# A change to a kernel

A Trainium2 kernel in Tile. Each change is traced through the code before it is run; then its result is given, and at the end why.

## The inputs

From the reference program:

~~~python
D_MODEL = 1024
BATCH = 1
SEQ = 512
DEPTH = 2
HEAD_DIM = 64
N_SLOTS = 8
DILATED_GROUPS = ((128, 1), (512, 4), (2048, 16))
N_GROUPS = len(DILATED_GROUPS)
HALF_SPAN = 64
BLK = 64
ATT_WIDTH = N_SLOTS * HEAD_DIM
QKV_WIDTH = N_GROUPS * 3 * ATT_WIDTH
ALIBI_MAX = 8.0
POOL_WINDOWS = (2, 4, 8, 16)
POOL_GROUP = 128
POOL_WIDTH = len(POOL_WINDOWS) * POOL_GROUP
IN_WIDTH = QKV_WIDTH + POOL_WIDTH + 2 * D_MODEL
D_FF = -(-8 * D_MODEL // (3 * 256)) * 256
ALPHA = (2 * DEPTH) ** 0.25
BETA = (8 * DEPTH) ** -0.25
LN_EPS = 1e-5
N_MOD = 6
kernel_name = "hybrid_dilated_attn_pool_deepnorm_adaln"
_drawn_inputs = setup_inputs
def setup_inputs(seed: int = 0) -> dict:
    key = jax.random.key(seed)
    ks = jax.random.split(key, 20)
    f32 = jnp.float32
    nrm = lambda k, shape, s: jax.random.normal(k, shape, f32) * s
    L = DEPTH
    return {
        "x": nrm(ks[0], (BATCH, SEQ, D_MODEL), 1.0),
        "c": nrm(ks[1], (BATCH, D_MODEL), 1.0),
        "w_ada": nrm(ks[2], (L, D_MODEL, N_MOD * D_MODEL), 0.2 * D_MODEL ** -0.5),
        "b_ada": nrm(ks[3], (L, N_MOD * D_MODEL), 0.01),
        "w_in": nrm(ks[4], (L, D_MODEL, IN_WIDTH), D_MODEL ** -0.5),
        "w_pool_mix": nrm(ks[5], (L, len(POOL_WINDOWS), POOL_GROUP, POOL_GROUP), POOL_GROUP ** -0.5),
        "pool_scale": 1.0 + nrm(ks[6], (L, POOL_WIDTH), 0.1),
        "w_att_out": nrm(ks[7], (L, ATT_WIDTH, D_MODEL), ATT_WIDTH ** -0.5),
        "w_pool_out": nrm(ks[8], (L, POOL_WIDTH, D_MODEL), POOL_WIDTH ** -0.5),
        "w_o": nrm(ks[9], (L, D_MODEL, D_MODEL), BETA * D_MODEL ** -0.5),
        "ln1_g": 1.0 + nrm(ks[10], (L, D_MODEL), 0.05),
        "ln1_b": nrm(ks[11], (L, D_MODEL), 0.02),
        "w_ffn_in": nrm(ks[12], (L, D_MODEL, 2 * D_FF), D_MODEL ** -0.5),
        "w_ffn_out": nrm(ks[13], (L, D_FF, D_MODEL), BETA * D_FF ** -0.5),
        "ln2_g": 1.0 + nrm(ks[14], (L, D_MODEL), 0.05),
        "ln2_b": nrm(ks[15], (L, D_MODEL), 0.02),
    }
def setup_inputs(seed=0):
    import zlib
    import numpy as np
    out = dict(_drawn_inputs(seed))
    spreads = {}
    factors = {'b_ada': 6.908}
    for name, (base, spread) in spreads.items():
        noise = np.random.default_rng([zlib.crc32(name.encode()), seed]).standard_normal(out[name].shape)
        drawn = base * np.exp(spread * noise) if base else spread * noise
        out[name] = __import__('jax').numpy.asarray(drawn.astype(out[name].dtype))
    for name, factor in factors.items():
        out[name] = (out[name] * factor).astype(out[name].dtype)
    return out
~~~

## The kernel

This version passes the check below. Parts that the changes do not touch are left out, as marked.

~~~python
import math
from contextlib import ExitStack
import numpy as np
import concourse.bacc as bacc
import concourse.bass as bass
import concourse.tile as tile
from concourse import mybir
from concourse._compat import with_exitstack
from concourse.bass_utils import run_bass_kernel_spmd
F32 = mybir.dt.float32
F32R = mybir.dt.float32r
AF = mybir.ActivationFunctionType
ALU = mybir.AluOpType
D = 1024
S = 512
L = 2
HD = 64
NH = 8
NG = 3
RATES = (1, 4, 16)
SPAN = 64
ATT = NH * HD
WINDOWS = (2, 4, 8, 16)
DFF = 2816
P = 128
KD = D // P
KF = DFF // P
NT = S // P
ALPHA = (2 * L) ** 0.25
EPS = 1e-5
NEG = -1e30
NRES = 5
TAIL_MIX = "g0 c0 a1 c0 c0 b1 c1 a2 c0 c0 c1 c0 c1 b2 c2 a3 c1 c1 h c2 h c1 c2 h h b3 c3 h h y c2 c2 c3 c2 c3 y c3 c3 c3"
TAIL_FFN = "g0 h h c0 h g1 c0 h c1 c0 c1 g2 c0 c0 c2 g3 h c0 c1 h h c2 h c1 c1 c3 c1 c2 c3 y y c2 c2 c3 c2 y c3 c3 c3"
TAIL_END = "g0 c0 g1 c0 c1 g2 c1 c2 e3 c2 c3 c3"
NBR = 3
NW = 8
def slope(g, h):
    return 2.0 ** (-8.0 * (8 * g + h + 1) / 24.0)
class Net:
    def __init__(self, ctx, tc, a):
        self.tc = tc
        self.nc = tc.nc
        self.a = a
        pool = lambda name, bufs, **k: ctx.enter_context(tc.tile_pool(name=name, bufs=bufs, **k))
        self.cst = pool("cst", 1)
        self.sb = pool("sb", 1)
        self.ps = pool("ps", 1, space=bass.MemoryType.PSUM)
        self.dr = pool("dr", 1, space=bass.MemoryType.DRAM)
        self.n = 0
# ... lines 51 to 56 left out
    def chunks(self):
        a, out = self.a, []
        res = lambda k: "w" if k < 4 else "g"
        for l in range(L):
            out += [(a["w_in"][l, k], res(k) if l == 0 else res(7 - k), -1) for k in range(KD)]
            out += [(a["w_in"][l, k], "w") for k in range(8, 12)]
            out += [(a["w_in"][l, k], "w") for k in range(36, 40)]
            out += [(a["w_in"][l, k], "w") for k in range(12, 36)]
            for m in range(8):
                if m % 2 == 0:
                    out.append((a["w_pool_out"][l, m // 2], "w"))
                out.append((a["w_in"][l, 48 + m], "w"))
            for m in range(8):
                if m % 2 == 0:
                    out.append((a["w_att_out"][l, m // 2], "w"))
                out.append((a["w_in"][l, 40 + m], "w"))
            out += [(a["w_o"][l, k], "w" if 3 <= k < 7 else "g", 2 * l) for k in range(KD)]
            out += [(a["w_ffn_in"][l, m], "w" if m < 4 or m >= 2 * NBR else "g", -1 if m < 2 * NBR else None) for m in range(2 * KF)]
            out += [(a["w_ffn_out"][l, k], res(k - KF + NRES) if k >= KF - NRES else "w", 2 * l + 1) for k in range(KF)]
        return out
    def prefetch(self, loads, splits, scales=None):
        n = len(self.plan)
        scales = max(splits, scales or splits)
        loads = max(loads, scales)
        info = lambda i: (self.plan[i] + (None,))[2]
        for i in range(min(n, self.pos + loads)):
            if i not in self.raws and i not in self.ready:
                self.raws[i] = self.chunk(self.plan[i][0])
        for i in range(min(n, self.pos + scales)):
            if i in self.raws and i not in self.scaled and info(i) is not None and info(i) >= 0:
                assert not self.ada
                self.scaled.add(i)
                self.nc.gpsimd.tensor_mul(self.raws[i], self.raws[i], self.gate[info(i)][0])
        for i in range(min(n, self.pos + splits)):
            if i not in self.ready:
                raw = self.raws.pop(i)
                if self.plan[i][1] == "w":
                    hi, lo = (self.t("w", [P, D], F32R, NW) for _ in range(2))
                else:
                    hi, lo = self.g([P, D], F32R), self.g([P, D], F32R)
                self.split(hi, lo, raw, info(i) == -1)
                self.ready[i] = (hi, lo)
    def weights(self, loads=7, splits=3):
        self.prefetch(max(loads, 1), max(splits, 1), loads - 1)
        w = self.ready[self.pos]
        self.ready[self.pos] = True
        self.pos += 1
        return w
    def defer(self, n, fn):
        self.later.append([n, fn])
# ... lines 107 to 119 left out
    def drain(self):
        while self.later or self.attn or self.ada:
            self.slot()
    def name(self, s):
        self.n += 1
        return f"{s}_{self.n}"
    def t(self, tag, shape, dt, bufs):
        return self.sb.tile(shape, dt, tag=tag, name=self.name(tag), bufs=bufs)
    def g(self, shape=(P, 2, S), dt=F32):
        return self.t("g", list(shape), dt, 23)
    def bank(self, tag="mm"):
        return self.ps.tile([P, S], F32, tag=tag, name=self.name(tag), bufs={"mm": 4, "s": 2, "pt": 2}[tag])
    def consts(self):
        nc, a = self.nc, self.a
        self.ident = self.cst.tile([P, P], F32, name="ident")
        self.eps = self.cst.tile([P, 1], F32, name="eps")
        self.silc = self.cst.tile([P, D], F32, name="silc")
        self.tab = self.cst.tile([P, 4, 256], F32, name="tab")
        self.qsc = self.cst.tile([P, 8], F32, name="qsc")
        self.edge = self.cst.tile([P, 4, 2, 8], F32, name="edge")
        self.bcol = self.cst.tile([P, L, 48], F32, name="bcol")
        self.pcol = self.cst.tile([P, L, 4], F32, name="pcol")
        self.mod = self.cst.tile([P, L, 48], F32, name="modc")
# ... lines 143 to 145 left out
        nc.gpsimd.dma_start(out=self.ident, in_=a["k_ident"])
        nc.gpsimd.dma_start(out=self.bcol, in_=a["b_col"])
        one = self.cst.tile([1, P], F32, name="one")
        nc.vector.memset(one, 1.0)
        nc.scalar.activation(self.row, self.row, AF.Silu)
        nc.scalar.activation(self.t("nm", [P, 1], F32, 4), self.eps, AF.Sqrt)
        self.sbank = [self.bank() for _ in range(2)]
        for hf in range(2):
            nc.tensor.matmul(self.sbank[hf], lhsT=one, rhs=self.row[:, hf * S : hf * S + S], start=True, stop=True)
        b1 = self.bcol[:, :, 0:32].rearrange("p l (k e) -> p l k e", e=2)[:, :, :, 1]
        for b in (b1, self.bcol[:, :, 32:48]):
            nc.gpsimd.tensor_scalar(b, b, 1.0, None, op0=ALU.add)
    def more_consts(self):
        nc, a = self.nc, self.a
        nc.gpsimd.dma_start(out=self.qsc, in_=a["k_qsc"])
        nc.gpsimd.dma_start(out=self.tab, in_=a["k_tab"])
        nc.gpsimd.dma_start(out=self.edge, in_=a["k_edge"])
        nc.gpsimd.dma_start(out=self.pcol, in_=a["p_col"])
    def chunk(self, src):
        raw = self.t("raw", [P, D], F32, 7)
        self.nc.sync.dma_start(out=raw, in_=src)
        return raw
    def split(self, dst_hi, dst_lo, src, pool=False):
        self.nc.scalar.copy(dst_hi, src)
        (self.nc.gpsimd if pool else self.nc.vector).tensor_sub(dst_lo, src, dst_hi.bitcast(F32))
    def ada_load(self, l, m):
        return self.chunk(self.a["w_ada"][l, m])
    def ada_part(self, l, m, raw):
        self.nc.vector.scalar_tensor_tensor(raw, raw, 1.0, self.silc, op0=ALU.mult, op1=ALU.mult, accum_out=self.mod[:, l, m : m + 1])
    def ada_bias(self, l, m, n):
        c = slice(m, m + n)
        self.nc.vector.tensor_add(self.mod[:, l, c], self.mod[:, l, c], self.bcol[:, l, c])
    def ada_run(self, lc, mc, lg, mg, out):
        nc = self.nc
        cols = [(lc, mc + i) for i in range(16)] if lc < L else []
        jobs = cols + [(lg, mg + i) for i in range(KD)]
        raws = {}
        for i in range(len(jobs) + 1):
            if i < len(jobs):
                raws[i] = self.ada_load(*jobs[i])
            if i >= 1:
                self.ada_part(*jobs[i - 1], raws.pop(i - 1))
            if i and i == len(cols):
                self.ada_bias(lc, mc, 16)
            yield
        self.ada_bias(lg, mg, KD)
        yield
        pt = self.bank("pt")
        nc.tensor.transpose(pt[0:KD, 0:P], self.mod[:, lg, mg : mg + KD], self.ident)
        gr = self.t("gr", [KD, P], F32, 1)
        nc.vector.tensor_copy(gr, pt[0:KD, 0:P])
        d = self.dr.tile([1, D], F32, tag="dg", name=self.name("dg"), bufs=2)
        nc.gpsimd.dma_start(out=d.rearrange("o (k p) -> (o k) p", k=KD), in_=gr)
        row = self.g([P, D])
        nc.gpsimd.dma_start(out=row, in_=d.broadcast_to([P, D]))
        out.append(row)
    def mm3(self, out, whi, wlo, xhi, xlo, first, last):
        mm = self.nc.tensor.matmul
        mm(out, lhsT=whi, rhs=xhi, start=first, stop=False)
        mm(out, lhsT=whi, rhs=xlo, start=False, stop=False)
        mm(out, lhsT=wlo, rhs=xhi, start=False, stop=last)
    def proj(self, out, w, x, ks, woff=0, cols=slice(None)):
        hi, lo = w
        for i, k in enumerate(ks):
            o = woff + i * P
            xk = x(k)
            self.mm3(out[:, cols], hi[:, o : o + P], lo[:, o : o + P], xk[:, 0, cols], xk[:, 1, cols], i == 0, i == len(ks) - 1)
    def rstd(self, ss, n=1):
        nc = self.nc
        r = self.t("rs", [P, n], F32, 4)
        ve = self.t("ve", [P, n], F32, 4)
        tmp = self.t("nt", [P, n], F32, 4)
        nc.scalar.activation(r, ss, AF.Sqrt, bias=self.eps, scale=1.0 / D)
        nc.vector.tensor_scalar(ve, ss, 1.0 / D, EPS, op0=ALU.mult, op1=ALU.add)
        nc.vector.reciprocal(r, r)
        if n == 1:
            nc.vector.scalar_tensor_tensor(tmp, r, ve, r, op0=ALU.mult, op1=ALU.mult)
        else:
            nc.vector.tensor_mul(tmp, r, r)
            nc.vector.tensor_mul(tmp, tmp, ve)
        nc.vector.tensor_scalar(tmp, tmp, -0.5, 1.5, op0=ALU.mult, op1=ALU.add)
        nc.vector.tensor_mul(r, r, tmp)
        return r
    def stats(self, x, sm, junk):
        nc = self.nc
        nm = self.t("nm", [P, 1], F32, 4)
        ss = self.t("ss", [P, 1], F32, 4)
        nc.vector.tensor_scalar(nm, sm, -1.0 / D, None, op0=ALU.mult)
        nc.scalar.activation(junk, x, AF.Square, bias=nm, scale=1.0, accum_out=ss)
        return nm, self.rstd(ss)
    def norm0(self, x, sm):
        nc = self.nc
        hn = self.g([P, D])
        nm, r = self.stats(x, sm, hn)
        nc.vector.tensor_mul(nm, nm, r)
        nc.scalar.activation(hn, x, AF.Identity, bias=nm, scale=r)
        return hn
    def new_h(self):
        self.hA = [self.t("h", [P, 4, 2, S], F32R, 2) for _ in range(2)]
    def h(self, k):
        return self.hA[k // 4][:, k % 4]
    def h_turn(self, hn):
        nc = self.nc
        pbs = []
        for b in range(2):
            pb = self.bank("s")
            for i in range(4):
                k = 4 * b + i
                nc.tensor.transpose(pb[:, i * P : i * P + P], hn[:, k * P : k * P + P], self.ident)
            pbs.append(pb)
        return pbs
    def first_h(self):
        nc = self.nc
        xin = self.a["x"].rearrange("(i r) d -> r i d", r=NT)
        xs = [self.g([P, D]) for _ in range(NT)]
        for t in range(NT):
            nc.sync.dma_start(out=xs[t], in_=xin[t])
        hnT = [self.g([P, 2, S]) for _ in range(4)]
        hs = [self.g([P, D]) for _ in range(NT)]
        self.araw = {}
        self.first_ada(0, 0)
        self.prefetch(1, 0)
        self.first_ada(1, 0)
        nm = self.t("nm4", [P, NT], F32, 1)
        ss = self.t("ss4", [P, NT], F32, 1)
        rs = {}
        def stat(t):
            st = self.t("bst", [P, 2, 6], F32, 2)
            mv = self.t("mv", [P, 2], F32, 2)
            for i in range(2):
                nc.vector.bn_stats(out=st[:, i, :], in_=xs[t][:, i * S : i * S + S])
            nc.vector.bn_aggr(out=mv, in_=st)
            nc.vector.tensor_scalar(nm[:, t : t + 1], mv[:, 0:1], -1.0, None, op0=ALU.mult)
            nc.vector.tensor_scalar(ss[:, t : t + 1], mv[:, 1:2], float(D), None, op0=ALU.mult)
        def stat_act(t):
            sm = self.t("sm", [P, 2], F32, 4)
            nc.scalar.activation(hs[t], xs[t], AF.Identity, accum_out=sm[:, 0:1])
            nc.scalar.activation(nm[:, t : t + 1], sm[:, 0:1], AF.Copy, scale=-1.0 / D)
            nc.scalar.activation(hs[t], xs[t], AF.Square, bias=nm[:, t : t + 1], scale=1.0, accum_out=ss[:, t : t + 1])
        def root(t):
            c = slice(t, t + 2)
            rs[t // 2] = self.rstd(ss[:, c], 2)
        def norm(t, eng):
            r = rs[t // 2][:, t % 2 : t % 2 + 1]
            eng.tensor_scalar(hs[t], xs[t], nm[:, t : t + 1], r, op0=ALU.add, op1=ALU.mult)
        def turn(t, vec):
            for b in range(2):
                pb = self.bank("pt" if b else "s")
                for i in range(4):
                    k = 4 * b + i
                    nc.tensor.transpose(pb[:, i * P : i * P + P], hs[t][:, k * P : k * P + P], self.ident)
                for i in range(2):
                    o = hnT[2 * b + i][:, :, t * P : t * P + P]
                    s = pb[:, i * 2 * P : (i + 1) * 2 * P].rearrange("p (a n) -> p a n", a=2)
                    if (i, b) in vec:
                        nc.vector.tensor_copy(o, s)
                    else:
                        nc.scalar.copy(o, s)
        def silc(hf):
            nc.scalar.copy(self.silc[:, hf * S : hf * S + S], self.sbank[hf])
        stat(0)
        stat(1)
        root(0)
        norm(0, nc.gpsimd)
        norm(1, nc.gpsimd)
        stat_act(2)
        silc(0)
# ... lines 313 to 315 left out
        norm(2, nc.vector)
        norm(3, nc.gpsimd)
        self.ada_part(0, 0, self.araw[0][0])
        turn(0, [])
        turn(1, [])
        self.prefetch(1, 1)
        self.ada_part(0, 1, self.araw[0][1])
        self.ada_bias(0, 0, 2)
        turn(2, [(0, 0), (0, 1)])
        turn(3, [(0, 0), (0, 1)])
        return hnT
    def first_ada(self, k, stage):
        if stage == 0:
            self.araw[k] = [self.ada_load(0, 2 * k + c) for c in range(2)]
        else:
            for c in range(2):
                self.ada_part(0, 2 * k + c, self.araw[k][c])
            self.ada_bias(0, 2 * k, 2)
    def first_h_tile(self, hnT, k):
        nc = self.nc
        hh = self.h(k)
        src = hnT[k // 2][:, k % 2, :]
        nc.vector.tensor_scalar(src, src, self.mod[:, 0, 2 * k + 1 : 2 * k + 2], self.mod[:, 0, 2 * k : 2 * k + 1], op0=ALU.mult, op1=ALU.add)
        self.split(hh[:, 0, :], hh[:, 1, :], src)
    def values(self, l, hnT, pend):
        nc = self.nc
        self.vb = [self.g([P, 2, S]) for _ in range(NT)]
        w, pv = {}, {}
        def part(k, p, g):
            hh, tk, c = self.h(k), slice(p * P, p * P + P), slice(g * S, g * S + S)
            mm = nc.tensor.matmul
            mm(pv[p, g], lhsT=hh[:, 0, tk], rhs=w[k][0][:, c], start=k == 0, stop=False)
            mm(pv[p, g], lhsT=hh[:, 0, tk], rhs=w[k][1][:, c], start=False, stop=False)
            mm(pv[p, g], lhsT=hh[:, 1, tk], rhs=w[k][0][:, c], start=False, stop=k == KD - 1)
        def done(p, g):
            if (p + g) % 2:
                nc.vector.tensor_copy(self.vb[p][:, g, :], pv[p, g])
            else:
                nc.scalar.copy(self.vb[p][:, g, :], pv[p, g])
        if hnT is not None:
            first = [(p, g) for g in range(2) for p in range(NT)][:7]
            for (p, g), tag in zip(first, ["mm"] * 4 + ["s"] * 2 + ["pt"]):
                pv[p, g] = self.bank(tag)
            self.first_h_tile(hnT, 0)
            self.first_ada(1, 1)
            for k in range(KD):
                w[k] = self.weights(2, 2 if k + 1 < KD else 1)
                if k + 2 < KD:
                    self.first_ada(k + 2, 0)
                for i, (p, g) in enumerate(first):
                    part(k, p, g)
                    if i == 0 and k + 1 < KD:
                        self.first_h_tile(hnT, k + 1)
                if k + 2 < KD:
                    self.first_ada(k + 2, 1)
            for p, g in first:
                done(p, g)
            rest = [(3, 1)]
        else:
            for k in range(KD):
                w[k] = self.weights(4, 1)
            rest = [(p, g) for p in range(NT) for g in range(2)]
        for p, g in rest:
            pv[p, g] = self.bank("mm" if hnT is None else "pt")
            for k in range(KD):
                part(k, p, g)
            if (p, g) == (3, 1):
                self.prefetch(4, 2)
            next(pend, None)
            done(p, g)
        self.vs = [self.g([P, 2, S]) for _ in range(3)]
        def shifted(j, vp):
            for b, tag in enumerate(("s", "pt")):
                sh = range(4) if b == 0 else range(4, 5)
                pt = self.bank(tag)
                for i, s in enumerate(sh):
                    nc.tensor.transpose(pt[:, i * P : i * P + P], vp[:, s].rearrange("d p i -> d (p i)"), self.ident)
                for i, s in enumerate(sh):
                    o = self.vs[s // 2][:, s % 2, j * P : j * P + P]
                    if i % 2:
                        nc.scalar.copy(o, pt[:, i * P : i * P + P])
                    else:
                        nc.vector.tensor_copy(o, pt[:, i * P : i * P + P])
        for j in range(4):
            self.slot()
            pb = self.bank()
            self.proj(pb, self.weights(), self.h, range(KD))
            self.defer(2, lambda j=j, vp=self.padded(pb): shifted(j, vp))
    def padded(self, pb):
        nc = self.nc
        vp = self.t("kp", [P, 5, 4, 32], F32, 2)
        src = pb.rearrange("d (p i) -> d p i", p=4)
        nc.gpsimd.memset(vp[:, 0, :, 0:16], 0.0)
        nc.gpsimd.memset(vp[:, 4, :, 16:32], 0.0)
        for p in range(4):
            mid = src[:, p, 16:112].rearrange("d (s i) -> d s i", s=3)
            if p % 2:
                nc.scalar.copy(vp[:, 1:4, p], mid)
            else:
                nc.vector.tensor_copy(vp[:, 1:4, p], mid)
        nc.scalar.copy(vp[:, 0, :, 16:32], src[:, :, 0:16])
        nc.vector.tensor_copy(vp[:, 4, :, 0:16], src[:, :, 112:128])
        return vp
    def qk(self, l, j):
# ... lines 420 to 423 left out
        dst = {"q0": self.t("q0", [P, S], F32, 2), "q1": qk1[:, 0], "k1": qk1[:, 1], "q2": qk2[:, 0], "k2": qk2[:, 1]}
        for i, nm in enumerate(("q0", "k0", "q1", "k1", "q2", "k2")):
            self.slot()
            pb = self.bank()
            self.proj(pb, self.weights(), self.h, range(KD))
            if nm == "k0":
                out[nm] = self.padded(pb)
            else:
                out[nm] = dst[nm]
                if nm[0] == "q":
                    c = j if nm == "q0" else 4 + j
                    o, i = dst[nm], pb
                    if nm == "q0":
                        o = o.rearrange("d (t p i) -> d p t i", t=4, p=4)
                        i = i.rearrange("d (p t i) -> d p t i", p=4, t=4)
                    nc.scalar.activation(o, i, AF.Copy, scale=self.qsc[:, c : c + 1])
                else:
                    nc.vector.tensor_copy(dst[nm], pb)
        return out
    def attention(self, j, x, res):
# ... lines 444 to 476 left out
        def transposes(blk):
            ptr[blk] = self.g([P, 2, S])
            for h in range(2):
                pt = self.bank("pt")
                for ti in range(2):
                    for b in range(2):
                        c = (2 * ti + b) * P
                        nc.tensor.transpose(pt[:, c : c + P], pr[blk][:, h, ti, b * P : b * P + P], self.ident)
                if h:
                    nc.vector.tensor_copy(ptr[blk][:, h], pt)
                else:
                    nc.scalar.copy(ptr[blk][:, h], pt)
        def values(blk):
            s, tt = divmod(blk, 2)
            if tt == 0:
                pvs[s] = self.bank()
            pv = pvs[s]
            for ti in range(2):
                t = 2 * tt + ti
                for b in range(2):
                    for h in range(2):
                        hd = (2 * j + h) * HD
                        c = (2 * ti + b) * P
                        rhs = ptr[blk][:, h, c : c + P]
                        if s == 0:
                            o = pv[64 * h : 64 * h + 64].rearrange("d (p i) -> d p i", p=4)[:, :, 32 * t : 32 * t + 32]
                            rhs = rhs.rearrange("k (p i) -> k p i", p=4)
                            v = self.vs[(t + b) // 2][:, (t + b) % 2, hd : hd + HD]
                        else:
                            o = pv[64 * h : 64 * h + 64, t * P : t * P + P]
                            v = self.vb[t][:, b, hd : hd + HD]
                        nc.tensor.matmul(o, lhsT=v, rhs=rhs, start=b == 0, stop=b == 1)
        def exchange():
            d1 = self.dr.tile([4, 4, 32, 4], F32, tag="d1", name=self.name("d1"), bufs=2)
            sv = sta.rearrange("q t h e -> q t (h e)")
            for p in range(4):
                nc.gpsimd.dma_start(out=d1[p].rearrange("t i e -> i t e"), in_=sv[32 * p : 32 * p + 32])
            nc.gpsimd.dma_start(out=st[:, 0].rearrange("q p h e -> q p (h e)"), in_=d1.rearrange("p t i e -> (t i) p e"))
# ... lines 515 to 529 left out
        def spread():
            pt = self.bank("pt")
            nc.tensor.transpose(pt[0:16, 0:P], wt.rearrange("q s h p -> q (s h p)"), self.ident)
            wr = self.t("wr", [16, P], F32, 2)
            nc.vector.tensor_copy(wr, pt[0:16, 0:P])
            d2 = self.dr.tile([2, 2, S], F32, tag="d2", name=self.name("d2"), bufs=2)
            nc.gpsimd.dma_start(out=d2.rearrange("s h (p i) -> (s h p) i", p=4), in_=wr)
            wb = self.g([P, 2, S])
            for h in range(2):
                nc.gpsimd.dma_start(out=wb[64 * h : 64 * h + 64], in_=d2[:, h][None].broadcast_to([64, 2, S]))
            return wb
        def combine(wb):
            for s in range(2):
                nc.vector.tensor_mul(wb[:, s], pvs[s], wb[:, s])
            nc.vector.tensor_add(wb[:, 0], wb[:, 0], wb[:, 1])
            at = self.g([P, 2, S], F32R)
            self.split(at[:, 0], at[:, 1], wb[:, 0])
            res.append(at)
# ... lines 548 to 565 left out
    def pooling(self, l, res):
        nc = self.nc
        mix = self.t("q0", [P, 4, P], F32, 2)
        nc.gpsimd.dma_start(out=mix, in_=self.a["w_mix"][l])
        mw = self.g([P, 2, 4, P], F32R)
        self.split(mw[:, 0], mw[:, 1], mix)
        def mixed(g, pp):
            pm = self.bank()
            self.mm3(pm, mw[:, 0, g], mw[:, 1, g], pp[:, 0], pp[:, 1], True, True)
            po = self.g([P, 2, S], F32R)
            sc = self.pcol[:, l, g : g + 1]
            nc.scalar.activation(po[:, 0], pm, AF.Copy, scale=sc)
            nc.vector.scalar_tensor_tensor(po[:, 1], pm, sc, po[:, 0].bitcast(F32), op0=ALU.mult, op1=ALU.subtract)
            res.append(po)
        for g, win in enumerate(WINDOWS):
            self.slot()
            pb = self.bank()
            self.proj(pb, self.weights(), self.h, range(KD))
            E = S + 16
            u = self.g([P, D])
            nc.gpsimd.memset(u[:, 0:8], 0.0)
            nc.gpsimd.memset(u[:, 8 + S : E], 0.0)
            nc.vector.tensor_copy(u[:, 8 : 8 + S].rearrange("c (i p) -> c p i", p=4), pb.rearrange("c (p i) -> c p i", p=4))
            cur = self.g([P, D])
            nc.vector.tensor_add(cur[:, 1:E], u[:, 0 : E - 1], u[:, 1:E])
            lo, hi, sft = 1, E, 1
            for i in range(g):
                nb = self.g([P, D])
                lo, hi = lo + sft, hi - sft
                nc.vector.tensor_add(nb[:, lo:hi], cur[:, lo - sft : hi - sft], cur[:, lo + sft : hi + sft])
                cur = nb
                sft *= 2
            for i in range(2):
                o = cur[:, 8:16] if i == 0 else cur[:, S : S + 8]
                nc.vector.tensor_mul(o, o, self.edge[:, g, i])
            v = u[:, 8 : 8 + S]
            nc.vector.scalar_tensor_tensor(v, cur[:, 8 : 8 + S], 1.0 / win, v, op0=ALU.mult, op1=ALU.subtract)
            pp = self.g([P, 2, S], F32R)
            nat = v.rearrange("c (i p) -> c p i", p=4)
            cls = lambda z: z.rearrange("c (p i) -> c p i", p=4)
            nc.scalar.copy(cls(pp[:, 0]), nat)
            nc.vector.tensor_sub(cls(pp[:, 1]), nat, cls(pp[:, 0].bitcast(F32)))
            self.defer(3, lambda g=g, pp=pp: mixed(g, pp))
    def gates(self, l, pooled):
        nc = self.nc
        ty = []
        for m in range(8):
            self.slot()
            if m % 2 == 0:
                wp = self.weights()
                tm = self.g([P, 2, S])
                ty += [tm[:, 0], tm[:, 1]]
            pg = self.bank()
            self.proj(pg, self.weights(), self.h, range(KD))
            nc.scalar.activation(ty[m], pg, AF.Sigmoid)
            py = self.bank()
            self.proj(py, wp, lambda k: pooled[k], range(4), woff=(m % 2) * S)
            nc.vector.tensor_mul(ty[m], ty[m], py)
        return ty
    def merge(self, l, att, ty):
        nc = self.nc
        out = []
        for m in range(8):
            self.slot()
            if m % 2 == 0:
                wa = self.weights()
                sg = self.g([P, 2, S])
            pg = self.bank()
            self.proj(pg, self.weights(), self.h, range(KD))
            s = sg[:, m % 2]
            nc.scalar.activation(s, pg, AF.Sigmoid)
            if m == 7:
                self.prefetch(7, 6)
            py = self.bank()
            self.proj(py, wa, lambda k: att[k], range(4), woff=(m % 2) * S)
            nc.vector.tensor_mul(s, s, py)
            nc.vector.tensor_add(s, s, ty[m])
            mg = self.g([P, 2, S], F32R)
            self.split(mg[:, 0], mg[:, 1], s)
            out.append(mg)
        self.drain()
        return out
    def tail(self, src, nres, rows, xsrc, xdst, nxt, script, hook=None):
        nc = self.nc
        K = len(src)
        tags = ("s", "s", "pt", "pt", "mm", "mm", "mm", "mm")
        acc = [[self.bank(tags[2 * t + hf]) for hf in range(2)] for t in range(NT)]
        def gemm(t, k, w, hfs=(0, 1)):
            hi, lo = w
            tk = slice(t * P, t * P + P)
            mm = nc.tensor.matmul
            for part, ws in ((0, (hi, lo)), (1, (hi,))):
                for wi, wx in enumerate(ws):
                    for hf in hfs:
                        mm(acc[t][hf], lhsT=src[k][:, part, tk], rhs=wx[:, hf * S : hf * S + S],
                               start=k == 0 and part == 0 and wi == 0, stop=k == K - 1 and part == 1)
        for k in range(K - nres):
            w = self.weights()
            for t in range(NT):
                gemm(t, k, w)
        g, b = rows()
        res = {k: self.weights(4, 1) for k in range(K - nres, K)}
        nc.scalar.activation(self.t("nm", [P, 1], F32, 4), self.eps, AF.Sqrt)
        chains = []
        ks = range(K - nres, K)
        for tok in script.split():
            if tok == "y":
                yield
            elif tok == "h":
                hook()
            elif tok[0] == "c":
                next(chains[int(tok[1])], None)
            else:
                t = int(tok[1])
                part = {"g": ks, "e": ks, "a": ks[:2], "b": ks[2:]}[tok[0]]
                if tok[0] != "b":
                    x = self.g([P, D])
                    nc.gpsimd.dma_start(out=x, in_=xsrc(t))
                    chains.append(self.chain(t, acc[t], x, g, b, xdst(t), nxt))
                for hfs in ((0,), (1,)) if tok[0] == "e" else ((0, 1),):
                    for k in part:
                        gemm(t, k, res[k], hfs)
    def chain(self, t, acc, x, g, b, dst, nxt):
        nc = self.nc
        z, hn = self.g([P, D]), self.g([P, D])
        sm = self.t("sm", [P, 2], F32, 4)
        half = [slice(hf * S, hf * S + S) for hf in range(2)]
        for hf, c in enumerate(half):
            nc.vector.scalar_tensor_tensor(z[:, c], x[:, c], ALPHA, acc[hf], op0=ALU.mult, op1=ALU.add, accum_out=sm[:, hf : hf + 1])
        nm = self.t("nm", [P, 1], F32, 4)
        ss = self.t("ss", [P, 1], F32, 4)
        nc.vector.tensor_scalar(nm, sm[:, 0:1], sm[:, 1:2], -1.0 / D, op0=ALU.add, op1=ALU.mult)
        nc.scalar.activation(hn, z, AF.Square, bias=nm, scale=1.0, accum_out=ss)
        nc.vector.scalar_tensor_tensor(x, z, nm, g, op0=ALU.add, op1=ALU.mult)
        yield
        r = self.rstd(ss)
        if nxt is None:
            for c in half:
                nc.vector.scalar_tensor_tensor(z[:, c], x[:, c], r, b[:, c], op0=ALU.mult, op1=ALU.add)
                nc.sync.dma_start(out=dst[:, c], in_=z[:, c])
            return
        sm2 = self.t("sm", [P, 2], F32, 4)
        nc.vector.scalar_tensor_tensor(z, x, r, b, op0=ALU.mult, op1=ALU.add, accum_out=sm2[:, 0:1])
        nc.gpsimd.dma_start(out=dst, in_=z)
        nm = self.t("nm", [P, 1], F32, 4)
        ss = self.t("ss", [P, 1], F32, 4)
        nc.vector.tensor_scalar(nm, sm2[:, 0:1], -1.0 / D, None, op0=ALU.mult)
        nc.scalar.activation(hn, z, AF.Square, bias=nm, scale=1.0, accum_out=ss)
        yield
        r = self.rstd(ss)
        nc.vector.tensor_mul(nm, nm, r)
        nc.scalar.activation(hn, z, AF.Identity, bias=nm, scale=r)
        yield
        pbs = self.h_turn(hn)
        yield
        tmp = [self.t("q0", [P, 4, P], F32, 2) for _ in range(2)]
        l, which = nxt
        for k in range(KD):
            m = 16 * which + 2 * k
            sh, sc = self.mod[:, l, m : m + 1], self.mod[:, l, m + 1 : m + 2]
            i = k % 4
            nc.vector.tensor_scalar(tmp[k // 4][:, i, :], pbs[k // 4][:, i * P : i * P + P], sc, sh, op0=ALU.mult, op1=ALU.add)
        for q in range(2):
            nc.scalar.copy(self.hA[q][:, :, 0, t * P : t * P + P], tmp[q])
        yield
        for q in range(2):
            hh = self.hA[q][:, :, :, t * P : t * P + P]
            nc.vector.tensor_sub(hh[:, :, 1], tmp[q], hh[:, :, 0].bitcast(F32))
    def rows(self, l, i):
        nc = self.nc
        g = self.g([P, D])
        b = self.g([P, D])
        nc.gpsimd.dma_start(out=g, in_=self.a[f"ln{i}_g"][l : l + 1, :].broadcast_to([P, D]))
        nc.gpsimd.dma_start(out=b, in_=self.a[f"ln{i}_b"][l : l + 1, :].broadcast_to([P, D]))
        return g, b
    def ffn_in(self, l, pend, br):
        nc = self.nc
        gt = [None] * KF
        def fin(m, pa, pb):
            tmp = self.g([P, 2, S])
            nc.scalar.activation(tmp[:, 0], pa, AF.Silu)
            nc.vector.tensor_mul(tmp[:, 1], tmp[:, 0], pb)
            gt[m] = self.g([P, 2, S], F32R)
            self.split(gt[m][:, 0], gt[m][:, 1], tmp[:, 1])
        for i in range(2 * NBR):
            self.proj(br[i][1], br[i][0], self.h, range(KD), cols=slice(256, 512))
            if i % 2:
                self.prefetch(4, (i + 1) // 2)
                fin(i // 2, br[i - 1][1], br[i][1])
        for m in range(NBR, KF):
            pq = []
            for i in range(2):
                self.slot()
                pb = self.bank()
                self.proj(pb, self.weights(), self.h, range(KD))
                pq.append(pb)
            fin(m, *pq)
        return gt
    def run(self):
        a = self.a
        self.consts()
        xs = [self.dr.tile([NT, P, D], F32, name=f"xs{i}") for i in range(3)]
        xin = a["x"].rearrange("(i r) d -> r i d", r=NT)
        xout = a["out"].rearrange("(i r) d -> r i d", r=NT)
        xsrc = [lambda t: xin[t]] + [lambda t, s=s: s[t] for s in xs]
        xdst = [lambda t, s=s: s[t] for s in xs] + [lambda t: xout[t]]
        hnT = self.first_h()
        self.new_h()
        pend = iter(())
        for l in range(L):
            self.values(l, hnT if l == 0 else None, pend)
            if l == 0:
                self.more_consts()
            pooled, att = [], []
            self.pooling(l, pooled)
            self.ada.append(self.ada_run(l, 16, l, 32, self.gate[2 * l]))
            for j in range(4):
                x = self.qk(l, j)
                self.attn.append(self.attention(j, x, att))
            ty = self.gates(l, pooled)
            merged = self.merge(l, att, ty)
            self.new_h()
            br = []
            hook = lambda: br.append((self.weights(4, 1), None))
            pend = self.tail(merged, KD, lambda: self.rows(l, 1), xsrc[2 * l], xdst[2 * l], (l, 1), TAIL_MIX, hook)
            next(pend)
            for i in range(2 * NBR):
                w = br[i][0]
                pb = self.bank("mm" if i < 4 else "pt")
                self.proj(pb, w, self.h, range(KD), cols=slice(0, 256))
                br[i : i + 1] = [(w, pb)]
                if i == 0:
                    next(pend)
                if i == 2 * NBR - 2:
                    next(pend, None)
            self.ada.append(self.ada_run(l + 1, 0, l, 40, self.gate[2 * l + 1]))
            gt = self.ffn_in(l, pend, br)
            self.drain()
            if l + 1 < L:
                self.new_h()
            ahead = iter(range(1, 20))
            pend = self.tail(gt, NRES, lambda: self.rows(l, 2), xsrc[2 * l + 1], xdst[2 * l + 1],
                             (l + 1, 0) if l + 1 < L else None, TAIL_FFN if l + 1 < L else TAIL_END,
                             lambda: self.prefetch(4, min(8, next(ahead))))
            next(pend, None)
@with_exitstack
def encoder(ctx: ExitStack, tc: tile.TileContext, a):
    with tc.manual_schedule():
        Net(ctx, tc, a).run()
def constants():
    ident = np.eye(P, dtype=np.float32)
    tab = np.zeros((4, P, 256), np.float32)
    row, col = np.arange(P)[:, None], np.arange(256)[None, :]
    qp, qi = row // 32, row % 32
    kb, kp, ki = col // 128, (col % 128) // 32, col % 32
    for v, t in enumerate((0, 1, 3)):
        qt = 128 * t + 4 * qi + qp
        kt = 128 * t - 64 + 128 * kb + 4 * ki + kp
        d = np.abs(kt - qt)
        ok = (d <= SPAN) & (kt >= 0) & (kt < S)
# ... lines 826 to 835 left out
    t = np.arange(S)
    for g, w in enumerate(WINDOWS):
        cnt = np.clip(t + w // 2, 0, S) - np.clip(t - w // 2, 0, S)
        edge[g, 0], edge[g, 1] = w / cnt[:8], w / cnt[-8:]
# ... lines 840 to 846 left out
def layout(i):
    c = np.ascontiguousarray
    i = {k: np.asarray(v) for k, v in i.items()}
    w_in = i["w_in"]
    tile_m = lambda w: w.reshape(L, KD, P, -1, P).transpose(0, 3, 2, 1, 4).reshape(L, -1, P, D)
    qkv = w_in[:, :, : 9 * ATT].reshape(L, D, NG, 3, 4, P)
    v12 = qkv[:, :, 1:, 2].reshape(L, KD, P, 2 * ATT)
    v0 = tile_m(c(qkv[:, :, 0, 2]).reshape(L, D, ATT))
    qk = tile_m(c(qkv[:, :, :, :2].transpose(0, 1, 4, 2, 3, 5)).reshape(L, D, 24 * P))
    rest = tile_m(w_in[:, :, 9 * ATT :])
    out_w = lambda w: w.reshape(L, 4, P, 4, 2, P).transpose(0, 3, 2, 4, 1, 5).reshape(L, 4, P, D)
    f = i["w_ffn_in"].reshape(L, D, 2, KF, P).transpose(0, 1, 3, 2, 4).reshape(L, D, 2 * DFF)
    ada = i["w_ada"].reshape(L, D, 6, KD, P).transpose(0, 2, 3, 4, 1)
    cols = ada[:, [0, 1, 3, 4]].reshape(L, 2, 2, KD, P, D).transpose(0, 1, 3, 2, 4, 5)
    ada = np.concatenate([cols.reshape(L, 32, P, D), ada[:, [2, 5]].reshape(L, 16, P, D)], axis=1)
    b_ada = i["b_ada"].reshape(L, 6, KD, P)
    b_col = b_ada[:, [0, 1, 3, 4]].reshape(L, 2, 2, KD, P).transpose(0, 1, 3, 2, 4).reshape(L, 32, P)
# ... lines 864 to 883 left out
def kernel(**inputs):
    arrays = layout(inputs)
    nc = bacc.Bacc("TRN2", target_bir_lowering=False, num_devices=1)
    a = {}
    for n, v in arrays.items():
        a[n] = nc.dram_tensor(n, v.shape, mybir.dt.from_np(v.dtype), kind="ExternalInput").ap()
    a["out"] = nc.dram_tensor("out", (S, D), F32, kind="ExternalOutput").ap()
    with tile.TileContext(nc) as tc:
        encoder(tc, a)
    r = run_bass_kernel_spmd(nc, [arrays], core_ids=[0])
    return r.results[0]["out"].reshape(1, S, D)
~~~

## The check

Each version is built for the chip and then run in the instruction-level simulator with its race detector on. The run must end, and the outputs must be finite and agree with the reference within bounds. A version can fail by a data race, a semaphore race, a deadlock, NaN or inf, wrong values, a read of memory that it has not written, or a refusal by the build. The simulator fills memory that was never written with NaN and refuses most reads of bytes that still belong to an earlier tile. Tile gives a tile its slot at its first write; tiles of one tag take their slots in the order in which the code first writes them, while other ready work may be reordered; a deadlock over slots is found when the kernel is built.

## Change 1, to the kernel above

~~~diff
--- before.py
+++ after.py
@@ -30,9 +30,9 @@
 EPS = 1e-5
 NEG = -1e30
 NRES = 5
-TAIL_MIX = "g0 c0 a1 c0 c0 b1 c1 a2 c0 c0 c1 c0 c1 b2 c2 a3 c1 c1 h c2 h c1 c2 h h b3 c3 h h y c2 c2 c3 c2 c3 y c3 c3 c3"
-TAIL_FFN = "g0 h h c0 h g1 c0 h c1 c0 c1 g2 c0 c0 c2 g3 h c0 c1 h h c2 h c1 c1 c3 c1 c2 c3 y y c2 c2 c3 c2 y c3 c3 c3"
-TAIL_END = "g0 c0 g1 c0 c1 g2 c1 c2 e3 c2 c3 c3"
+TAIL_MIX = "g0x8 c0 g1x2 c0 c0 g1x6 c1 g2x2 c0 c0 c0 c1 c0 c0 c1 g2x6 c2 g3x2 c1 c1 c1 h c2 h c1 c1 c2 h h g3x6 c3 h h nx2 c2 c2 c2 c3 c2 c2 c3 nx8 c3 nx2 c3 c3 c3 c3"
+TAIL_FFN = "g0x5 h h c0 h g1x5 c0 h c1 c0 c1 g2x5 c2 g3x3 c0 g3x2 c0 c0 h c0 c0 h h c2 h c1 c1 c1 nx4 c3 c1 c1 c2 c1 nx4 c3 c2 c2 c2 c3 c2 c2 nx4 c3 c3 c3 c3 c3 nx4"
+TAIL_END = "g0x5 c0 g1x5 c0 c1 g2x5 c1 c2 e3 c2 c3 c3"
 NBR = 3
 NW = 8
 def slope(g, h):
@@ -204,12 +204,13 @@
         mm(out, lhsT=whi, rhs=xhi, start=first, stop=False)
         mm(out, lhsT=whi, rhs=xlo, start=False, stop=False)
         mm(out, lhsT=wlo, rhs=xhi, start=False, stop=last)
-    def proj(self, out, w, x, ks, woff=0, cols=slice(None)):
+    def proj(self, out, w, x, ks, woff=0, cols=slice(None), ends=None):
         hi, lo = w
-        for i, k in enumerate(ks):
-            o = woff + i * P
+        a, b = ends or (ks[0], ks[-1])
+        for k in ks:
+            o = woff + k * P
             xk = x(k)
-            self.mm3(out[:, cols], hi[:, o : o + P], lo[:, o : o + P], xk[:, 0, cols], xk[:, 1, cols], i == 0, i == len(ks) - 1)
+            self.mm3(out[:, cols], hi[:, o : o + P], lo[:, o : o + P], xk[:, 0, cols], xk[:, 1, cols], k == a, k == b)
     def rstd(self, ss, n=1):
         nc = self.nc
         r = self.t("rs", [P, n], F32, 4)
@@ -337,7 +338,7 @@
         src = hnT[k // 2][:, k % 2, :]
         nc.vector.tensor_scalar(src, src, self.mod[:, 0, 2 * k + 1 : 2 * k + 2], self.mod[:, 0, 2 * k : 2 * k + 1], op0=ALU.mult, op1=ALU.add)
         self.split(hh[:, 0, :], hh[:, 1, :], src)
-    def values(self, l, hnT, pend):
+    def values(self, l, hnT):
         nc = self.nc
         self.vb = [self.g([P, 2, S]) for _ in range(NT)]
         w, pv = {}, {}
@@ -372,16 +373,17 @@
                 done(p, g)
             rest = [(3, 1)]
         else:
-            for k in range(KD):
-                w[k] = self.weights(4, 1)
             rest = [(p, g) for p in range(NT) for g in range(2)]
         for p, g in rest:
             pv[p, g] = self.bank("mm" if hnT is None else "pt")
             for k in range(KD):
+                if k not in w:
+                    w[k] = self.weights(4, 1)
                 part(k, p, g)
+                if hnT is None and k % 4 == 3:
+                    yield
             if (p, g) == (3, 1):
                 self.prefetch(4, 2)
-            next(pend, None)
             done(p, g)
         self.vs = [self.g([P, 2, S]) for _ in range(3)]
         def shifted(j, vp):
@@ -645,7 +647,7 @@
             out.append(mg)
         self.drain()
         return out
-    def tail(self, src, nres, rows, xsrc, xdst, nxt, script, hook=None):
+    def tail(self, src, nres, rows, xsrc, xdst, nxt, script, calls):
         nc = self.nc
         K = len(src)
         tags = ("s", "s", "pt", "pt", "mm", "mm", "mm", "mm")
@@ -666,25 +668,27 @@
         g, b = rows()
         res = {k: self.weights(4, 1) for k in range(K - nres, K)}
         nc.scalar.activation(self.t("nm", [P, 1], F32, 4), self.eps, AF.Sqrt)
-        chains = []
-        ks = range(K - nres, K)
+        chains, at = {}, [K - nres] * NT
         for tok in script.split():
-            if tok == "y":
-                yield
-            elif tok == "h":
-                hook()
-            elif tok[0] == "c":
-                next(chains[int(tok[1])], None)
-            else:
-                t = int(tok[1])
-                part = {"g": ks, "e": ks, "a": ks[:2], "b": ks[2:]}[tok[0]]
-                if tok[0] != "b":
-                    x = self.g([P, D])
-                    nc.gpsimd.dma_start(out=x, in_=xsrc(t))
-                    chains.append(self.chain(t, acc[t], x, g, b, xdst(t), nxt))
-                for hfs in ((0,), (1,)) if tok[0] == "e" else ((0, 1),):
-                    for k in part:
-                        gemm(t, k, res[k], hfs)
+            tok, n = (tok.split("x") + ["1"])[:2]
+            for i in range(int(n)):
+                if tok[0] in calls:
+                    calls[tok[0]]()
+                elif tok[0] == "c":
+                    next(chains[int(tok[1])], None)
+                else:
+                    t = int(tok[1])
+                    if t not in chains:
+                        x = self.g([P, D])
+                        nc.gpsimd.dma_start(out=x, in_=xsrc(t))
+                        chains[t] = self.chain(t, acc[t], x, g, b, xdst(t), nxt)
+                    if tok[0] == "e":
+                        for hf in range(2):
+                            for k in range(K - nres, K):
+                                gemm(t, k, res[k], (hf,))
+                    else:
+                        gemm(t, at[t], res[at[t]])
+                        at[t] += 1
     def chain(self, t, acc, x, g, b, dst, nxt):
         nc = self.nc
         z, hn = self.g([P, D]), self.g([P, D])
@@ -720,17 +724,17 @@
         yield
         tmp = [self.t("q0", [P, 4, P], F32, 2) for _ in range(2)]
         l, which = nxt
-        for k in range(KD):
-            m = 16 * which + 2 * k
-            sh, sc = self.mod[:, l, m : m + 1], self.mod[:, l, m + 1 : m + 2]
-            i = k % 4
-            nc.vector.tensor_scalar(tmp[k // 4][:, i, :], pbs[k // 4][:, i * P : i * P + P], sc, sh, op0=ALU.mult, op1=ALU.add)
         for q in range(2):
+            for i in range(4):
+                m = 16 * which + 8 * q + 2 * i
+                sh, sc = self.mod[:, l, m : m + 1], self.mod[:, l, m + 1 : m + 2]
+                nc.vector.tensor_scalar(tmp[q][:, i, :], pbs[q][:, i * P : i * P + P], sc, sh, op0=ALU.mult, op1=ALU.add)
             nc.scalar.copy(self.hA[q][:, :, 0, t * P : t * P + P], tmp[q])
-        yield
+            yield
         for q in range(2):
             hh = self.hA[q][:, :, :, t * P : t * P + P]
             nc.vector.tensor_sub(hh[:, :, 1], tmp[q], hh[:, :, 0].bitcast(F32))
+            yield
     def rows(self, l, i):
         nc = self.nc
         g = self.g([P, D])
@@ -738,7 +742,7 @@
         nc.gpsimd.dma_start(out=g, in_=self.a[f"ln{i}_g"][l : l + 1, :].broadcast_to([P, D]))
         nc.gpsimd.dma_start(out=b, in_=self.a[f"ln{i}_b"][l : l + 1, :].broadcast_to([P, D]))
         return g, b
-    def ffn_in(self, l, pend, br):
+    def ffn_in(self, l, br):
         nc = self.nc
         gt = [None] * KF
         def fin(m, pa, pb):
@@ -771,11 +775,14 @@
         xdst = [lambda t, s=s: s[t] for s in xs] + [lambda t: xout[t]]
         hnT = self.first_h()
         self.new_h()
-        pend = iter(())
         for l in range(L):
-            self.values(l, hnT if l == 0 else None, pend)
             if l == 0:
+                for _ in self.values(0, hnT):
+                    pass
                 self.more_consts()
+            else:
+                for _ in vals:
+                    pass
             pooled, att = [], []
             self.pooling(l, pooled)
             self.ada.append(self.ada_run(l, 16, l, 32, self.gate[2 * l]))
@@ -786,28 +793,28 @@
             merged = self.merge(l, att, ty)
             self.new_h()
             br = []
-            hook = lambda: br.append((self.weights(4, 1), None))
-            pend = self.tail(merged, KD, lambda: self.rows(l, 1), xsrc[2 * l], xdst[2 * l], (l, 1), TAIL_MIX, hook)
-            next(pend)
-            for i in range(2 * NBR):
-                w = br[i][0]
-                pb = self.bank("mm" if i < 4 else "pt")
-                self.proj(pb, w, self.h, range(KD), cols=slice(0, 256))
-                br[i : i + 1] = [(w, pb)]
-                if i == 0:
-                    next(pend)
-                if i == 2 * NBR - 2:
-                    next(pend, None)
+            def bridge():
+                for i in range(2 * NBR):
+                    pb = self.bank("mm" if i < 4 else "pt")
+                    for ks in (range(4), range(4, 8)):
+                        self.proj(pb, br[i][0], self.h, ks, cols=slice(0, 256), ends=(0, 7))
+                        if ks[-1] == 7:
+                            br[i] = (br[i][0], pb)
+                        yield
+            pre = bridge()
+            calls = {"h": lambda: br.append((self.weights(4, 1), None)), "n": lambda: next(pre)}
+            self.tail(merged, KD, lambda: self.rows(l, 1), xsrc[2 * l], xdst[2 * l], (l, 1), TAIL_MIX, calls)
             self.ada.append(self.ada_run(l + 1, 0, l, 40, self.gate[2 * l + 1]))
-            gt = self.ffn_in(l, pend, br)
+            gt = self.ffn_in(l, br)
             self.drain()
             if l + 1 < L:
                 self.new_h()
             ahead = iter(range(1, 20))
-            pend = self.tail(gt, NRES, lambda: self.rows(l, 2), xsrc[2 * l + 1], xdst[2 * l + 1],
-                             (l + 1, 0) if l + 1 < L else None, TAIL_FFN if l + 1 < L else TAIL_END,
-                             lambda: self.prefetch(4, min(8, next(ahead))))
-            next(pend, None)
+            more = l + 1 < L
+            vals = self.values(l + 1, None) if more else None
+            calls = {"h": lambda: self.prefetch(4, min(8, next(ahead))), "n": lambda: next(vals)}
+            self.tail(gt, NRES, lambda: self.rows(l, 2), xsrc[2 * l + 1], xdst[2 * l + 1],
+                      (l + 1, 0) if more else None, TAIL_FFN if more else TAIL_END, calls)
 @with_exitstack
 def encoder(ctx: ExitStack, tc: tile.TileContext, a):
     with tc.manual_schedule():
~~~

### Trace

1. The diff, hunk by hunk.
   - The three `TAIL_*` strings gain `x<count>` suffixes, `nxK` tokens and one token per single-k `gemm`.
   - `proj` takes its weight offset from `k` and its start/stop from `ends`.
   - `values` becomes a generator. Its weight fetch moves into the first (p, g), and it yields after k = 3 and k = 7.
   - `tail` is no longer a generator and parses counts. It touches the PSUM tags s/pt/mm and tag g.
   - `chain` does q = 0 then q = 1 with extra yields (tag `q0`, tiles `hA`).
   - `ffn_in` loses `pend`.
   - `run` gets a `bridge` generator and `calls`.

2. `proj`. All visible callers pass `range(KD)` or `range(4)`, so `k` equals the former `i`. The bridge passes `range(4)` then `range(4, 8)` with `ends=(0, 7)`. Start comes at k = 0 only, stop at k = 7 only, and offsets run 0 to 896. The open group sits alone in its bank between the two halves. The later `cols=slice(256, 512)` group in `ffn_in` starts after the first has ended. The Trainium skill's PSUM page says a first matmul clears bits and not data, so columns 0:256 survive.

3. Do the gemm counts match? Mix has `nres` = 8: g0x8, then 2+6 for each of g1, g2 and g3. FFN has `nres` = 5: g0x5, g1x5, g2x5, 3+2. END: three times x5, and `e3` runs its own loop. `at[t]` starts at K − nres and ends at K each time, so every group gets its stop.

4. Chain steps. The yields are: 1 after the first Square, 2 after the second Square, 3 after Identity, 4 after `h_turn`, 5 and 6 after the hi copies, 7 and 8 after the lo subtractions. Eight nexts finish a tile.
   - Mix c0: 1+2+3+2 = 8. c1: 1+1+1+3+2 = 8. c2: 1+1+1+3+2 = 8. c3: 1+1+1+1+4 = 8.
   - FFN c0: 1+1+1+1+2+2 = 8. c1: 1+1+3+2+1 = 8. c2: 1+1+1+3+2 = 8. c3: 1+1+1+5 = 8.
   
   All of `hA` is therefore written.

5. Generator trips. Bridge: 6 × 2 = 12 yields; mix has nx2, nx8, nx2 = 12. Values: 8 × 2 = 16 yields; FFN has 4 × nx4 = 16. No `StopIteration` arises. The last `done(3, 1)`, the prefetch and the shifted part run in `for _ in vals`. For l = 0, `values(0, hnT)` yields nothing and is consumed by its loop. `br` has six entries (six h) before the first n.

6. Is `h` read before it is written? The bridge reads columns 0:256, tiles 0 and 1. At `nx2`, c0 and c1 both stand at 8. Values group p reads tile p:
   - first nx4: c0 is at 8;
   - second nx4, after "c3 c1 c1 c2 c1": c1 is at 8;
   - third nx4: c2 is at 8;
   - fourth nx4: c3 is at 8.
   
   `ffn_in` follows the whole script. `self.new_h()` runs before `vals` is first advanced, so `self.h` names the new tiles.

7. PSUM tags. Tail uses s for t = 0, pt for t = 1 and mm for t = 2 and 3.
   - `h_turn` takes two s banks at step 4, read at 5 and 6. In mix c1's step 4 follows c0's step 6, c2's follows c1's step 6, and c3's follows c2's.
   - In FFN c1 does 4 and 5, then nx4, then 6; c2's step 4 comes after that.
   - The bridge's mm banks follow c2(1) and c3(1), and its pt banks follow c1(1).
   - Values (0,0) and (0,1) take the two banks that c2(1) read. (1,0) comes after c3(1) and `done(0, 0)`.
   
   No wait points at its own successor.

8. Tag `q0` (2 slots). `tmp` is first written at steps 5 and 6 and last read at 7 and 8. In both scripts step 5 of each chain follows step 8 of the previous one.

9. Tag g (23 slots), mix. Base: merged 8, w_o chunks 0, 1, 2, 7 as 8 tiles, rows 2 = 18.
   - x0 19, c0(1) 21, x1 22, c0(2) and c0(3) down to 20.
   - c1(1) 22, x2 23, c0(4) 22, c1(2) 21, c1(3) 20.
   - `c2`(1) 22, x3 23.
   
   The g-tag bridge chunks 4 and 5 come after g3x2 and g3x6 have freed 16. The peak is exactly 23.

10. Tag g, FFN. Base: gt 5, one res chunk 2, rows 2 = 9.
    - x0 10; two h 14; c0(1) 16; h 18; x1 19.
    - c0(2) 18; h 20; c1(1) 22; c0(3) 21; c1(2) 20.
    - x2 21; c2(1) 23; then `g3x3` asks for x3, the 24th.

    In the old order a fourth c0 preceded c2, giving 23. Does x3 deadlock? Its write is a DMA on the gpsimd queue. The next release is hn0, read last by the PE transposes of c0(4), which stand after `g3x3`.
    - Those three matmuls read `src`, `res` and acc[3], never x3.
    - The transposes need hn0 (c0(3), ACT, earlier) and the s banks (freed by c0(1)).
    - Nothing they need stands on the gpsimd queue behind x3: the lo splits of chunks 0 to 3 and the stores of c0(2) and c1(2) all come before it.
    - The next g tiles after x3 are vb[0], z3 and hn3, later.

    So hn0 is freed, x3 starts, and only c3(1) waits for it. This is a stall, not a cycle.

11. Does the unchanged structure show that a slot may be waited for from a later line? In mix, w_o chunks 3 to 6 hold all 8 slots of `w`, and the first h writes a `w` tile before `b3` frees them in the old script. The new script keeps this: h four times, then g3x6. ACT stops at the hi copy, but PE has only g3x6 next, whose acc and operands are ready. It closes by the engines having separate streams, and x3's wait has the same form.

12. FFN `w` slots. Res chunks hold 8 until g3x3, and 2 of them until g3x2. h number 5 is the first to want `w` (plan chunk 4 of w_in, `res(7 - k)`), and it follows g3x2. Eight h ready all eight chunks, so `self.weights(4, 1)` in the first values group only pops them and loads raws for chunks 8 to 10. `raw` has 7 slots and chunks 0 to 7 are consumed in order. The prefetch of 8 and 9 into `w` follows the last `part`.

13. Small tags (4 slots). Per chain, `nm` and `ss` from step 2 live until step 3. With c1 and c2 outstanding and c3(1) added, at most three or four `nm`/`ss` are live, each with earlier-line readers except these two. `rs`, `ve` and `nt` live within one step.

14. Operands. The new q loops slice `tmp[q][:, i, :]` from `pbs[q]`, with m = 16·which + 8q + 2i, the same columns as 2k. Engines are unchanged: VectorE reads PSUM and writes SBUF, with two column scalars. After FFN's first values groups, `done` writes vb into g slots, with 13 or so live, so there is room. Parts of the initial files (slot, attention) are left out, but later, attn and ada are empty during tails after `drain`, apart from deferred work not touched here.

15. Weighing. Counts, bank order, `h` coverage and weight slots all agree. The riskiest access is the write of x3 in FFN with 23 g tiles live. It closes by PE work, at the latest the c0(4) transposes, which depends on nothing behind x3. The residual doubt is how the build treats that 24th request. The forecast is that the version passes.

Verdict before the run: it passes the check (chance of passing: 84 in 100).

### Result

The version passed the check.

## Why change 1 passed

A near version read memory that it had not written, or went out of bounds:

~~~text
RuntimeError: Attempt to read data for sbuf tensor h_952_5740 (id: 725) accessed memory that's potentially conflicting with
  - h_600_3521 (line 127, id: 435)
~~~

From that version to this one:

~~~diff
--- before.py
+++ after.py
@@ -32,5 +32,5 @@
 NRES = 5
 TAIL_MIX = "g0x8 c0 g1x2 c0 c0 g1x6 c1 g2x2 c0 c0 c0 c1 c0 c0 c1 g2x6 c2 g3x2 c1 c1 c1 h c2 h c1 c1 c2 h h g3x6 c3 h h nx2 c2 c2 c2 c3 c2 c2 c3 nx8 c3 nx2 c3 c3 c3 c3"
-TAIL_FFN = "g0x5 h h c0 h g1x5 c0 h c1 c0 c1 g2x5 c2 g3x3 c0 g3x2 c0 c0 h c0 c0 h h c2 h c1 c1 nx4 c3 c1 c1 c2 c1 c1 c3 nx8 c2 c2 c2 c3 c2 c2 nx4 c3 c3 c3 c3 c3"
+TAIL_FFN = "g0x5 h h c0 h g1x5 c0 h c1 c0 c1 g2x5 c2 g3x3 c0 g3x2 c0 c0 h c0 c0 h h c2 h c1 c1 c1 nx4 c3 c1 c1 c2 c1 nx4 c3 c2 c2 c2 c3 c2 c2 nx4 c3 c3 c3 c3 c3 nx4"
 TAIL_END = "g0x5 c0 g1x5 c0 c1 g2x5 c1 c2 e3 c2 c3 c3"
 NBR = 3
~~~

The easiest place to break is the read of `h` by the `n` tokens. Each `next(vals)` runs four k of one group and stops at `if hnT is None and k % 4 == 3`, so two nexts make a group. `rest` has p outside g, so each `nx4` is exactly one p, reading `tk` = p * P to p * P + P. Those columns are written only by chain p in its steps 5 to 8.

In this version's `TAIL_FFN`, c0 and c1 stand at 8 before the first and second `nx4`, c2 at 8 before the third and c3 at 8 before the fourth, so every column is written in the new tile first.

The near version had `nx8` after c1's eighth step, with c2 and c3 at 2 or 3. Its second half is p = 2, while c2 stood at 3; `nx4` for p = 3 then ran with c3 at 3. Tag `h` has 2 slots, so those bytes still belonged to the older `h_600_3521`. The message names the tiles, not the instructions; p = 2 is the likely first reader.

The rule, that a tile's bytes must be written under its own name before most reads, comes from the check's statement and the message. `bridge` with `cols=slice(0, 256)` obeys it: c0 and c1 are complete at its first `nx2`.

On a chip. No chip run of this version is shown, and a pass in the simulator leaves that open.

The trace in hindsight. The forecast was right. Step 6 decided it: it matches each `nx4` to chain p, the ordering the near version broke. Recounted: eight steps per chain in both scripts, 12 bridge yields, 16 values yields, g at 23 in the mix and a 24th request in FFN for x3. Some steps slip in detail, none touching the verdict. Step 1 gives all three strings `nxK` tokens, but `TAIL_END` has none. Step 3 has `at[t]` end at K each time, but `e3` never advances it. Step 10 calls the three `gemm` calls of `g3x3` three matmuls, though each call issues six. Step 13 counts c1 as outstanding at c3(1), where c1 is already past step 3 in both scripts. Step 15 named x3 as riskiest; the pass settles that the build takes that stalled request, and the near run points to `h` coverage as the more fragile place. Step 14 touched left-out attention code, but `drain` is printed.

To carry over. When a script interleaves a consuming generator with the chains that fill its operand, count how many yields cover each column block and check that the filling chain has finished before that token.
